# A change to a kernel

A Trainium2 kernel in Tile for eight cores. Each change is traced through the code before it is run; then its result is given, and at the end why.

## The inputs

From the reference program:

~~~python
D_MODEL = 1024
BATCH = 1
SEQ = 512
DEPTH = 1
GRID_W = 64
CTX_LEN = 256
N_HEADS = 8
QK_NOPE_DIM = 128
ROPE_DIM = 64
V_HEAD_DIM = 128
QK_HEAD_DIM = QK_NOPE_DIM + ROPE_DIM
Q_LORA_RANK = 256
KV_LORA_RANK = 128
ROPE_BASE = 10000.0
ATTN_SCALE = QK_HEAD_DIM ** -0.5
Q_BLOCK = 128
POOL_WINDOWS = (2, 4, 8, 16)
POOL_GROUPS = 4
POOL_WIDTH = D_MODEL
POOL_GROUP_DIM = POOL_WIDTH // POOL_GROUPS
N_BRANCHES = 2
KV_IN = KV_LORA_RANK + ROPE_DIM
Q_OFF = KV_IN
POOL_OFF = Q_OFF + Q_LORA_RANK
GATE_OFF = POOL_OFF + POOL_WIDTH
IN_WIDTH = GATE_OFF + N_BRANCHES * D_MODEL
PEER_HEADS = 8
N_KEYS = 128
N_EXPERTS = N_KEYS * N_KEYS
PEER_QDIM = 256
PEER_HALF = PEER_QDIM // 2
PEER_TOPK = 16
TOKEN_CHUNK = 128
EPS = 1e-6
kernel_name = "hybrid_mla_pool_peer_dit_block"
_drawn_inputs = setup_float32
def setup_float32(seed: int = 0) -> dict:
    key = jax.random.key(0)
    ks = jax.random.split(key, 22)
    f32 = jnp.float32
    def nrm(k, shape, scale):
        return jax.random.normal(k, shape, f32) * scale
    def gain(k, shape):
        return 1.0 + 0.1 * jax.random.normal(k, shape, f32)
    return {
        "x": nrm(ks[0], (BATCH, SEQ, D_MODEL), 1.0),
        "c": nrm(ks[1], (BATCH, D_MODEL), 1.0),
        "ctx": nrm(ks[2], (BATCH, CTX_LEN, D_MODEL), 1.0),
        "c_ctx": nrm(ks[3], (D_MODEL,), 1.0),
        "w_ada": nrm(ks[4], (DEPTH, D_MODEL, 6 * D_MODEL), 0.5 * D_MODEL ** -0.5),
        "b_ada": nrm(ks[5], (DEPTH, 6 * D_MODEL), 0.01),
        "g_mix_pre": gain(ks[6], (DEPTH, D_MODEL)),
        "g_mix_post": gain(ks[7], (DEPTH, D_MODEL)),
        "g_ffn_pre": gain(ks[8], (DEPTH, D_MODEL)),
        "g_ffn_post": gain(ks[9], (DEPTH, D_MODEL)),
        "w_in": nrm(ks[10], (DEPTH, D_MODEL, IN_WIDTH), D_MODEL ** -0.5),
        "g_q_lora": gain(ks[11], (DEPTH, Q_LORA_RANK)),
        "w_uq": nrm(ks[12], (DEPTH, Q_LORA_RANK, N_HEADS * QK_HEAD_DIM), Q_LORA_RANK ** -0.5),
        "g_kv_lora": gain(ks[13], (DEPTH, KV_LORA_RANK)),
        "w_ukv": nrm(ks[14], (DEPTH, KV_LORA_RANK, N_HEADS * (QK_NOPE_DIM + V_HEAD_DIM)), KV_LORA_RANK ** -0.5),
        "w_pool": nrm(ks[15], (DEPTH, POOL_GROUPS, POOL_GROUP_DIM, POOL_GROUP_DIM), POOL_GROUP_DIM ** -0.5),
        "pool_scale": gain(ks[16], (DEPTH, POOL_WIDTH)),
        "w_out": nrm(ks[17], (DEPTH, D_MODEL, D_MODEL), D_MODEL ** -0.5),
        "peer_wq": nrm(ks[18], (DEPTH, D_MODEL, PEER_HEADS * PEER_QDIM), D_MODEL ** -0.5),
        "peer_keys": nrm(ks[19], (DEPTH, 2, N_KEYS, PEER_HALF), PEER_HALF ** -0.5),
        "peer_u": nrm(ks[20], (DEPTH, N_EXPERTS, D_MODEL), D_MODEL ** -0.5),
        "peer_v": nrm(ks[21], (DEPTH, N_EXPERTS, D_MODEL), D_MODEL ** -0.5),
    }
def setup_float32(seed=0):
    import zlib
    import numpy as np
    out = dict(_drawn_inputs(seed))
    spreads = {}
    factors = {'g_q_lora': 3.154}
    for name, (base, spread) in spreads.items():
        noise = np.random.default_rng([zlib.crc32(name.encode()), seed]).standard_normal(out[name].shape)
        drawn = base * np.exp(spread * noise) if base else spread * noise
        out[name] = __import__('jax').numpy.asarray(drawn.astype(out[name].dtype))
    for name, factor in factors.items():
        out[name] = (out[name] * factor).astype(out[name].dtype)
    return out
def setup_inputs():
    return {k: jnp.asarray(v).astype(jnp.bfloat16) for k, v in setup_float32(0).items()}
~~~

## The kernel

This version passes the check below. Parts that the changes do not touch are left out, as marked.

~~~python
import numpy as np
import ml_dtypes
import concourse.bass as bass
import concourse.tile as tile
from concourse import mybir
from concourse.masks import make_identity
from contextlib import ExitStack
BF = mybir.dt.bfloat16
F32 = mybir.dt.float32
I32 = mybir.dt.int32
AF = mybir.ActivationFunctionType
OP = mybir.AluOpType
# ... lines 13 to 16 left out
KB = 1024
# ... lines 18 to 23 left out
def _tables():
# ... lines 25 to 32 left out
    band = np.zeros((4, 512, 512), np.float32)
# ... lines 34 to 41 left out
    cso = np.zeros((8, 96, 128), np.float32)
# ... lines 43 to 49 left out
def kernel(tc, ins, outs):
    nc = tc.nc
    out = outs[0]
    V, S, P, T, SY = nc.vector, nc.scalar, nc.gpsimd, nc.tensor, nc.sync
    cso_np, csT_np, band_np, code_np = _tables()
    NC_ = len(code_np)
    cso_d = nc.inline_tensor(cso_np, name="cs_c")
    csT_d = nc.inline_tensor(csT_np, name="csT_c")
    band_d = nc.inline_tensor(band_np.astype(ml_dtypes.bfloat16), name="band_c")
# ... lines 59 to 61 left out
    with ExitStack() as st:
        cst = st.enter_context(tc.tile_pool(name="cst", bufs=1))
        wk = st.enter_context(tc.tile_pool(name="wk", bufs=2))
        main = st.enter_context(tc.tile_pool(name="main", bufs=1))
        psum = st.enter_context(tc.tile_pool(name="psum", bufs=4, space=bass.MemoryType.PSUM))
        def ps(name="ps"):
            return psum.tile([128, 512], F32, tag="ps", bufs=4, name=name)
        def psb(name="psb"):
            return psum.tile([128, 1024], BF, tag="ps", bufs=4, name=name)
        def ps2(name="ps2"):
            return psum.tile([128, 1024], F32, tag="s2", bufs=2, name=name)
        def rsqrt(o, ss, eng=P, np_=128):
            w = ss.shape[-1]
            v = wk.tile([128, 8], F32, tag="rsv", bufs=4, name="rsv")
            eng.tensor_scalar(v[:np_, :w], ss, EPS, None, OP.add)
            P.tensor_tensor(o, v[:np_, :w], mhalf[:np_, :w], OP.pow)
        def exchange(pairs, **kw):
            with tc.collective(replica_groups=GROUPS, shared_outs=[o for o, _ in pairs], sems=1) as c:
                n = 0
                for o, i in pairs:
                    n += c.remote_dma_broadcast_einops(o, i, remote_sem=c.sems[0], **kw)
                c.wait_inc(c.sems[0], n, acquire=[o for o, _ in pairs])
        order = ExitStack()
        E = mybir.EngineType
        order.enter_context(tc.manual_schedule(engines={E.PE, E.Activation, E.DVE, E.SP}))
        cc = cst.tile([128, 2, 8], BF, name="cc")
        S.dma_start(cc[:, 0, :], ins["c"][0, :].rearrange("(p k) -> p k", p=128))
# ... lines 89 to 98 stand in the diff
        SY.dma_start(w_ada1[:], wav[:, :, bass.ds(pid * 256, 256)])
# ... lines 100 to 109 stand in the diff
        make_identity(nc, ident[:])
        P.dma_start(grow[32:80, :], ins["b_ada"][0].rearrange("(k p) -> k p", p=128))
        for i, n in enumerate(("g_mix_pre", "g_ffn_pre", "g_mix_post", "g_ffn_post")):
            P.dma_start(grow[8 * i:8 * i + 8, :], ins[n][0].rearrange("(k p) -> k p", p=128))
        P.dma_start(grow[80:81, :], ins["g_kv_lora"][0:1, :])
        P.dma_start(grow[81:83, :], ins["g_q_lora"][0].rearrange("(k p) -> k p", p=128))
        mhalf = cst.tile([128, 8], F32, name="mhalf")
        P.memset(mhalf[:], -0.5)
        onesb = cst.tile([128, 128], BF, name="onesb")
        P.memset(onesb[:], 1.0)
        identf = cst.tile([128, 128], F32, name="identf")
        make_identity(nc, identf[:])
        epst = cst.tile([128, 1], F32, name="epst")
        P.memset(epst[:], EPS)
        heat = main.tile([128, 512], BF, offset=20 * KB, name="heat")
        V.memset(heat[:], 0.0)
        sst = cst.tile([128, 16], F32, name="sst")
        V.memset(sst[:], 0.0)
# ... lines 128 to 133 stand in the diff
                T.matmul(ph[:], lhsT=heat[:, 0:128], rhs=heat[:], start=True, stop=True)
        ccf = cst.tile([128, 2, 8], F32, name="ccf")
        S.activation(ccf[:], cc[:], AF.Tanh, scale=0.5)
        V.tensor_scalar(ccf[:], ccf[:], 0.5, 0.5, OP.mult, OP.add)
# ... lines 138 to 144 left out
        for b in range(2):
            for k in range(8):
                T.matmul(pm[:, 4 * b:4 * b + 4], lhsT=w_ada1[:, k, 128 * b:128 * b + 128], rhs=csil[:, k, :], start=k == 0, stop=k == 7)
# ... lines 148 to 150 left out
        V.tensor_add(my1[:, 0:4].rearrange("p (b c) -> p b c", c=2), mt[:], pmv[:, :, 2:4])
        mod1 = cst.tile([128, 8, 4], F32, name="mod1")
        exchange([(mod1[:], my1[:, 0:4])], repeat="R p f -> S p R f")
# ... lines 154 to 159 stand in the diff
        w_pool = cst.tile([128, 2, 128], BF, name="w_pool")
        wpv = ins["w_pool"][0, bass.ds(pid // 2, 1), :, bass.ds((pid % 2) * 128, 128)]
        SY.dma_start(w_pool[:], wpv.rearrange("o (k p) d -> p (o k) d", p=128))
        w_uq = cst.tile([128, 2, 256], BF, name="w_uq")
        SY.dma_start(w_uq[:, :, 0:192], ins["w_uq"][0].rearrange("(k p) n -> p k n", p=128)[:, :, bass.ds(pid * 192, 192)])
        w_ukv = cst.tile([128, 256], BF, name="w_ukv")
# ... lines 166 to 175 stand in the diff
            return d
        junk = wk.tile([128, 1024], BF, tag="junkA", bufs=1, name="junkA")
        S.activation(junk[:96], xo[:], AF.Square, scale=1.0 / 32, accum_out=sst[:96, 4:5])
        rsqrt(rst[:96, 4:5], sst[:96, 4:5], V, 96)
        krs = w_in[:, :, 128:192].rearrange("p k (a b f) -> p k a b f", a=2, b=2)
        rot = w_in[:, :, 448:512].rearrange("p k (a b f) -> p k a b f", a=2, b=2)
        S.mul(rot[:, :, :, 0, :], krs[:, :, :, 1, :], -1.0)
        S.copy(rot[:, :, :, 1, :], krs[:, :, :, 0, :])
# ... lines 184 to 203 left out
        pp = ps("pp")
        for h in range(2):
            ks = slice(4 * h, 4 * h + 4)
            pv = pto[:, 512 * h:512 * h + 384].rearrange("p (k s t) -> p k s t", k=4, s=3)
            V.tensor_mul(xot[:, ks], pv, am1[:, ks].unsqueeze(3).broadcast_to([128, 4, 3, 32]))
            V.tensor_add(xo3[:, ks], xot[:, ks], m1[:, ks].unsqueeze(3).broadcast_to([128, 4, 3, 32]))
# ... lines 210 to 217 stand in the diff
        square_x(0)
        square_x(1)
        kvn = main.tile([96, 512], BF, offset=118 * KB, name="kvn")
        junk = wk.tile([128, 256], BF, tag="junkB", bufs=2, name="junkB")
        S.activation(junk[:96, :128], pp[:96, 0:128], AF.Square, scale=128 ** -0.5, accum_out=sst[:96, 6:7])
        junk = wk.tile([128, 256], BF, tag="junkB", bufs=2, name="junkB")
        S.activation(junk[:96, :], pp[:96, 192:448], AF.Square, scale=1.0 / 16, accum_out=sst[:96, 7:8])
        tr = cst.tile([96, 2, 64], F32, name="tr")
        V.tensor_mul(tr[:, 0], pp[:96, 128:192], cso[:, 0:64])
        V.tensor_mul(tr[:, 1], pp[:96, 448:512], cso[:, 64:128])
        rsqrt(rst[:96, 6:8], sst[:96, 6:8], V, 96)
        V.tensor_add(kvn[:, 128:256].rearrange("p (a f) -> p a f", a=2), tr[:, 0:1].broadcast_to([96, 2, 64]), tr[:, 1:2].broadcast_to([96, 2, 64]))
# ... lines 230 to 244 stand in the diff
        T.matmul(pt[:, 96:192], lhsT=kvn[:, 128:256], rhs=ident[:96, :96], start=True, stop=True)
        for q in range(2):
            T.matmul(pt[:, 192 + 64 * q:256 + 64 * q], lhsT=kvn[:, 256 + 128 * q:384 + 128 * q], rhs=dq[:96, 0:64], start=True, stop=True)
        V.tensor_copy(lat[:, 96:192], pt[:, 96:192])
        V.tensor_scalar(lat[:, 256:320], pt[:, 256:320], gv[:, 82:83], None, OP.mult)
        S.mul(lat[:, 0:96], pt[:, 0:96], gv[:, 80:81])
        S.mul(lat[:, 192:256], pt[:, 192:256], gv[:, 81:82])
        kvT = main.tile([128, 8, 96], BF, offset=98 * KB, name="kvT")
# ... lines 253 to 272 stand in the diff
            for j in range(4):
                T.matmul(pt[:, 128 * j:128 * j + 128], lhsT=xs[:, j, 128 * k:128 * k + 128], rhs=dx[j][:], start=True, stop=True)
            if k % 2:
                S.activation(hT[:, k, :], pt[:], AF.Identity, bias=m1[:, k, 0:1], scale=am1[:, k, 0:1])
            else:
                V.tensor_scalar(hT[:, k, :], pt[:], am1[:, k, 0:1], m1[:, k, 0:1], OP.mult, OP.add)
# ... lines 279 to 284 stand in the diff
        w_out = main.tile([128, 8, 1024], BF, offset=134 * KB, name="w_out")
        wov = ins["w_out"][0].rearrange("(k p) n -> p k n", p=128)
        for i in range(8):
            SY.dma_start(w_out[:, i, :], wov[:, i, :])
        keys = cst.tile([128, 2, 128], BF, name="keys")
        SY.dma_start(keys[:], ins["peer_keys"][0].rearrange("p n c -> n p c"))
        uv = ins["peer_u"][0].rearrange("(e p) d -> p e d", p=128)
        uoff = [68, 70, 72, 82, 84, 86, 88, 74, 76, 78, 80, 90, 92, 94, 96, 98]
        ust = []
        def uload(n):
            for e in range(len(ust), n):
                u = main.tile([128, 1024], BF, offset=uoff[e] * KB, name=f"ust{e}")
# ... lines 297 to 302 stand in the diff
        qn = cst.tile([128, 512], BF, name="qn")
        qr = cst.tile([128, 512], BF, name="qr")
        vv = cst.tile([128, 6, 128], BF, name="vv")
        pq = ps("pq2")
        for k in range(2):
            T.matmul(pq[:], lhsT=w_uq[:, k, 128:256], rhs=cqv[:, k], start=k == 0, stop=k == 1)
        V.tensor_mul(qr[:], pq[:], cs_ch[:])
        pq = ps("pq")
# ... lines 311 to 317 left out
        def values():
            for js in ((0, 1, 2, 3), (4, 5)):
                pv = ps("pv")
                for i, j in enumerate(js):
                    T.matmul(pv[:, 128 * i:128 * i + 128], lhsT=kvf[:, 128 * j:128 * j + 128], rhs=w_ukv[:, 128:256], start=True, stop=True)
                S.copy(vv[:, js[0]:js[-1] + 1, :], pv[:, :128 * len(js)].rearrange("p (j d) -> p j d", d=128))
        spv, pbs, pTs = {}, {}, {}
        def score(j):
            sp = ps2("sp")
            for hh in range(2):
                o = sp[:, 512 * hh:512 * hh + 384]
                T.matmul(o, lhsT=qn[:, 128 * j:128 * j + 128], rhs=knT[:, 384 * hh:384 * hh + 384], start=True, stop=False)
# ... lines 330 to 356 stand in the diff
            for k in range(8):
                T.matmul(pg[:], lhsT=w_g[:, k, 128 * i:128 * i + 128], rhs=hT[:, k, :], start=k == 0, stop=k == 7)
            S.activation(gts[:, i], pg[:], AF.Tanh, scale=0.5)
            sc_ = (0.5, 0.5) if i == 0 else (psh[:], psh[:])
            P.tensor_scalar(gts[:, i], gts[:, i], sc_[0], sc_[1], OP.mult, OP.add)
        xp = main.tile([128, 4, 128], BF, offset=19 * KB, name="xp")
        def pool_in():
            pp = ps("pxp")
# ... lines 365 to 368 left out
        merged = main.tile([128, 4 * KB // 2], BF, offset=32 * KB, name="merged")
        yp = main.tile([128, 512], F32, offset=21 * KB, name="yp")
        def pool_out():
            pyp = ps("pyp")
            for j in range(4):
                src = [(j, 3 if j == 0 else 4 if j == 3 else 1)] + ([(j - 1, 0)] if j else []) + ([(j + 1, 2)] if j < 3 else [])
                for n, (i, b) in enumerate(src):
                    T.matmul(pyp[:, 128 * j:128 * j + 128], lhsT=xp[:, i, :], rhs=band[:, b, :], start=n == 0, stop=n == len(src) - 1)
            V.tensor_mul(yp[:], pyp[:], gts[:, 1])
# ... lines 378 to 382 left out
        scale_p(1)
        flip(0)
        score(2)
# ... lines 386 to 397 stand in the diff
                T.matmul(pm[:, 4 * b:4 * b + 4], lhsT=w_ada2[:, k, 128 * b:128 * b + 128], rhs=csil[:, k, :], start=k == 0, stop=k == 7)
        pmv = pm[:, 0:16].rearrange("p (b c) -> p b c", c=4)
# ... lines 400 to 416 stand in the diff
            w = main.tile([128, 8, 512], BF, offset=(32 + 8 * i) * KB, name=f"wq{i}")
            for h in range(4):
# ... lines 419 to 427 stand in the diff
            for k in range(8):
                T.transpose(pt[:, 128 * k:128 * k + 128], ust[e][:, 128 * k:128 * k + 128], ident[:])
            (V.tensor_copy if eng is V else eng.copy)(uT[:, e], pt[:].rearrange("p (k n) -> p k n", k=8))
        xrT = cst.tile([128, 8, 64], BF, name="xrT")
        pt = psb("ptx")
        for k in range(8):
            T.transpose(pt[:, 64 * k:64 * k + 64], xo[0:64, 128 * k:128 * k + 128], ident[:64, :64])
        V.tensor_copy(xrT[:], pt[:, 0:512].rearrange("p (k t) -> p k t", k=8))
        uflip(0, S)
        m2 = cst.tile([128, 32], F32, name="m2")
        am = cst.tile([128, 8], F32, name="am")
        gg = cst.tile([128, 2, 8], F32, name="gg")
        V.tensor_add(m2[:], mod2[:].rearrange("p r b -> p (r b)"), gv[:, 48:80])
        V.scalar_tensor_tensor(am[:], m2[:, 16:24], 1.0, gv[:, 8:16], OP.add, OP.mult)
        V.tensor_mul(gg[:, 0], m2[:, 0:8], gv[:, 16:24])
        V.tensor_mul(gg[:, 1], m2[:, 24:32], gv[:, 24:32])
# ... lines 444 to 458 stand in the diff
            r = cst.tile([128, 2, 64], F32, name=name)
# ... lines 460 to 497 stand in the diff
        P.iota(iot[:], [[1, 128]], base=0, channel_multiplier=0)
        V.tensor_add(i2[:], ident[:, 0:64], ident[:, 64:128])
        pt = psb("ptk")
        for p in range(2):
            T.transpose(pt[:, 128 * p:128 * p + 128], keys[:, p, :], ident[:])
        V.tensor_copy(keyT[:], pt[:, 0:256].rearrange("p (a n) -> p a n", a=2))
        quad = cst.tile([128, 4, 32], F32, name="quad")
        V.tensor_add(quad[:, 0, :], identf[:, 0:32], identf[:, 32:64])
# ... lines 506 to 532 stand in the diff
        def query(c):
            pq = ps("pqq")
            for i in range(2):
                for g in range(2):
                    ii = 8 * g + 2 * c + i
                    w = wqs[ii // 4][:, :, 128 * (ii % 4):128 * (ii % 4) + 128]
                    o = pq[:, 128 * i + 64 * g:128 * i + 64 * g + 64]
                    for src in (hf, hfl):
                        for k in range(8):
                            T.matmul(o, lhsT=w[:, k, :], rhs=src[:, k, :], start=src is hf and k == 0, stop=src is hfl and k == 7)
            S.copy(qT[:, 2 * c:2 * c + 2], pq[:, 0:256].rearrange("p (i g t) -> p i g t", i=2, g=2))
        def top16(c):
            pq = ps("psq")
            for i in range(2):
                T.matmul(pq[:, 128 * i:128 * i + 128], lhsT=qT[:, 2 * c + i].rearrange("p g t -> p (g t)"), rhs=keyT[:, i, :], start=True, stop=True)
            ii = (2 * c, 2 * c + 1)
            V.scalar_tensor_tensor(sc[:, 2 * c:2 * c + 2].bitcast(I32), pq[:, 0:256].bitcast(I32).rearrange("p (i n) -> p i n", i=2), -128,
                                   iot[:].unsqueeze(1).broadcast_to([128, 2, 128]), OP.bitwise_and, OP.bitwise_or)
            for i in ii:
                V.max(tv[:, i, 0:8], sc[:, i, :])
            for i in ii:
# ... lines 554 to 583 stand in the diff
        for i in range(5):
            n = 16 // (i + 1)
            V.tensor_add(cand[:, :, o:o + n], tv4[:, :, 0, i:i + 1].broadcast_to([128, 4, n]), tv4[:, :, 1, 0:n])
            o += n
        V.tensor_add(cand[:, :, o:o + 6].rearrange("p h (a b) -> p h a b", a=3), tv4[:, :, 0, 5:8].unsqueeze(3).broadcast_to([128, 4, 3, 2]),
                     tv4[:, :, 1, 0:2].unsqueeze(2).broadcast_to([128, 4, 3, 2]))
        V.tensor_add(cand[:, :, o + 6:o + 14], tv4[:, :, 0, 8:16], tv4[:, :, 1, 0:1].broadcast_to([128, 4, 8]))
# ... lines 591 to 614 left out
        for p in range(2):
# ... lines 616 to 620 left out
            with nc.allow_low_precision("one nonzero term, integers up to 127 are exact in bf16"):
                V.tensor_reduce(ab[:, p].rearrange("p (h k) -> p h k", h=4), eqt, AX.X, OP.add)
            for g in range(2):
                sl = slice(64 * g, 64 * g + 64)
                V.tensor_copy(bd[sl, p, g, :], ab[sl, p])
        V.tensor_reduce(sm[:, 0], ex[:], AX.X, OP.add)
        V.reciprocal(sm[:, 1], sm[:, 0])
# ... lines 628 to 642 stand in the diff
        iop = iob[:].rearrange("p (n two) -> p n two", two=2).unsqueeze(1).broadcast_to([128, 8, 64, 2])
        gr = []
        for h in range(2):
            gs = main.tile([128, 8, 16, 32], BF, offset=(106 + 8 * h) * KB, name=f"gs{h}")
            for c in range(4):
                def col(a):
                    t0 = 32 * h + 8 * c
# ... lines 650 to 657 left out
                for hh in range(2):
                    pg = ps("pG")
                    for u in range(4):
                        T.matmul(pg[:, 128 * u:128 * u + 128], lhsT=o2f[:, 4 * hh + u, :], rhs=o1f[:, 4 * hh + u, :], start=True, stop=True)
                    t0 = 8 * c + 4 * hh
                    S.copy(gs[:, :, :, t0:t0 + 4], pg[:].rearrange("p (u s i) -> p s i u", u=4, s=8))
                if h == 0 or c < 2:
                    hidden(10 + 4 * h + c)
            g = main.tile([128, 8, 16, 32], BF, offset=(90 + 8 * h) * KB, name=f"gr{h}")
            exchange([(g[:].rearrange("p s i t -> p s (i t)"), gs[:].rearrange("p s i t -> p s (i t)"))], rearrange="R p S f -> S p R f")
# ... lines 668 to 719 stand in the diff
~~~

## The check

Each version is built for the chip and then run in the instruction-level simulator with its race detector on. The run must end, and the outputs must be finite and agree with the reference within bounds. A version can fail by a data race, a semaphore race, a deadlock, NaN or inf, wrong values, a read of memory that it has not written, or a refusal by the build. The simulator fills memory that was never written with NaN and refuses most reads of bytes that still belong to an earlier tile. Tile gives a tile its slot at its first write; tiles of one tag take their slots in the order in which the code first writes them, while other ready work may be reordered; a deadlock over slots is found when the kernel is built.

## Change 1, to the kernel above

~~~diff
--- before.py
+++ after.py
@@ -89,10 +89,9 @@
         S.dma_start(cc[:, 1, :], ins["c_ctx"][:].rearrange("(p k) -> p k", p=128))
         w_in = main.tile([128, 8, 512], BF, offset=74 * KB, name="w_in")
         wiv = ins["w_in"][0].rearrange("(k p) n -> p k n", p=128)
-        def load_in(i):
-            SY.dma_start(w_in[:, 2 * i:2 * i + 2, 0:448], wiv[:, 2 * i:2 * i + 2, 0:448])
-        load_in(0)
-        load_in(1)
+        def load_in(i, eng=SY):
+            eng.dma_start(w_in[:, 2 * i:2 * i + 2, 0:448], wiv[:, 2 * i:2 * i + 2, 0:448])
+        load_in(0, S)
         pid = SY.partition_id()
         wav = ins["w_ada"][0].rearrange("(p k) n -> p k n", p=128)
         w_ada1 = main.tile([128, 8, 256], BF, offset=114 * KB, name="w_ada1")
@@ -100,10 +99,9 @@
         xo = main.tile([96, 1024], BF, offset=6 * KB, name="xo")
         SY.dma_start(xo[0:64, :], ins["x"][0, bass.ds(pid * 64, 64), :])
         SY.dma_start(xo[64:96, :], ins["ctx"][0, bass.ds(pid * 32, 32), :])
-        load_in(2)
-        load_in(3)
+        for i in range(1, 4):
+            load_in(i)
         cso = cst.tile([96, 128], F32, name="cso")
-        SY.dma_start(cso[:], cso_d[bass.ds(pid, 1), :, :].rearrange("o p f -> (o p) f"))
         my1 = main.tile([128, 2 * KB // 4], F32, offset=106 * KB, name="my1")
         grow = cst.tile([83, 128], BF, name="grow")
         ident = cst.tile([128, 128], BF, name="ident")
@@ -128,6 +126,7 @@
         mx4 = cst.tile([128, 4, 4], F32, name="mx4")
         V.memset(mx4[:], 0.0)
         rst = cst.tile([128, 16], F32, name="rst")
+        S.activation(rst[:, 15:16], sst[:, 15:16], AF.Tanh)
         def warm_pe(n):
             ph = ps("ph")
             for _ in range(n):
@@ -154,6 +153,7 @@
         xs = main.tile([128, 4, 1024], BF, offset=106 * KB, name="xs")
         for j in range(4):
             SY.dma_start(xs[:, j, :], ins["x"][0, 128 * j:128 * j + 128, :])
+        SY.dma_start(cso[:], cso_d[bass.ds(pid, 1), :, :].rearrange("o p f -> (o p) f"))
         w_xp = main.tile([128, 8, 256], BF, offset=28 * KB, name="w_xp")
         for i in range(2):
             SY.dma_start(w_xp[:, 4 * i:4 * i + 4, :], wiv[:, 4 * i:4 * i + 4, bass.ds((pid // 2) * 256 + 448, 256)])
@@ -166,10 +166,6 @@
         SY.dma_start(w_ukv[:], ins["w_ukv"][0, :, bass.ds(pid * 256, 256)])
         cs_ch = main.tile([128, 512], F32, offset=4 * KB, name="cs_ch")
         SY.dma_start(cs_ch[:], csT_d[:, :])
-        band = main.tile([128, 5, 128], BF, offset=0, name="band")
-        SY.dma_start(band[:], band_d[bass.ds(pid // 2, 1), :, :].rearrange("o p t -> p o t"))
-        psc = cst.tile([128, 1], BF, name="psc")
-        SY.dma_start(psc[:], ins["pool_scale"][0, bass.ds(pid * 128, 128)].rearrange("(p o) -> p o", o=1))
         def diag(src, n=128):
             d = wk.tile([128, 128], BF, tag="diag", bufs=6, name="diag")
             V.tensor_scalar(d[:n, :n], ident[:n, :n], src, None, OP.mult)
@@ -210,8 +206,8 @@
             for k in range(4 * h, 4 * h + 4):
                 T.matmul(pp[:96, :], lhsT=xoT[:, k, :], rhs=w_in[:, k, :], start=k == 0, stop=k == 7)
         def square_x(j):
-            junk = wk.tile([128, 1024], BF, tag="junkV" if j % 2 else "junkA", bufs=1, name="junk")
-            if j % 2:
+            junk = wk.tile([128, 1024], BF, tag="junkV" if j == 1 else "junkA", bufs=1, name="junk")
+            if j == 1:
                 V.scalar_tensor_tensor(junk[:], xs[:, j, :], 1.0 / 1024, xs[:, j, :], OP.mult, OP.mult, accum_out=sst[:, j:j + 1])
             else:
                 S.activation(junk[:], xs[:, j, :], AF.Square, scale=1.0 / 32, accum_out=sst[:, j:j + 1])
@@ -230,15 +226,16 @@
         V.tensor_copy(kvn[:, 0:128], pp[:96, 0:128])
         S.copy(kvn[:, 256:512], pp[:96, 192:448])
         square_x(2)
+        dk = diag(rst[:96, 6:7], 96)
+        dq = diag(rst[:96, 7:8], 96)
         wxT = main.tile([128, 2, 8, 128], BF, offset=24 * KB, name="wxT")
         wp = main.tile([128, 8, 128], BF, offset=17 * KB, name="wp")
+        pwt = []
         for q in range(2):
             pt = psb("pwt")
             for k in range(8):
                 T.transpose(pt[:, 128 * k:128 * k + 128], w_xp[:, k, 128 * q:128 * q + 128], ident[:])
-            (S.copy if q else V.tensor_copy)(wxT[:, q], pt[:].rearrange("p (k d) -> p k d", k=8))
-        dk = diag(rst[:96, 6:7], 96)
-        dq = diag(rst[:96, 7:8], 96)
+            pwt.append(pt)
         lat = main.tile([128, 4 * KB // 2], BF, offset=64 * KB, name="lat")
         pt = ps("pt2")
         T.matmul(pt[:, 0:96], lhsT=kvn[:, 0:128], rhs=dk[:96, :96], start=True, stop=True)
@@ -253,20 +250,21 @@
         kcT = main.tile([128, 8, 224], BF, offset=100 * KB, name="kcT")
         exchange([(kvT[:], lat[:, 0:96]), (kcT[:], lat[:, 96:320])], repeat="R p f -> S p R f")
         square_x(3)
+        for q in range(2):
+            V.tensor_copy(wxT[:, q], pwt[q][:].rearrange("p (k d) -> p k d", k=8))
         rsqrt(rst[:, 0:4], sst[:, 0:4], V)
         for m in range(2):
             pw = ps("pw")
             for k in range(4):
                 for q in range(2):
                     T.matmul(pw[:, 128 * k:128 * k + 128], lhsT=wxT[:, q, 4 * m + k, :], rhs=w_pool[:, q, :], start=q == 0, stop=q == 1)
-            (S.copy if m else V.tensor_copy)(wp[:, 4 * m:4 * m + 4, :], pw[:].rearrange("p (k c) -> p k c", k=4))
+            S.copy(wp[:, 4 * m:4 * m + 4, :], pw[:].rearrange("p (k c) -> p k c", k=4))
         kuq = w_uq[:, :, 128:192].rearrange("p k (a b f) -> p k a b f", a=2, b=2)
         ruq = w_uq[:, :, 192:256].rearrange("p k (a b f) -> p k a b f", a=2, b=2)
         P.tensor_scalar(ruq[:, :, :, 0, :], kuq[:, :, :, 1, :], -1.0, None, OP.mult)
         P.tensor_copy(ruq[:, :, :, 1, :], kuq[:, :, :, 0, :])
-        psh = cst.tile([128, 1], F32, name="psh")
-        P.tensor_scalar(psh[:], psc[:], 0.5, None, OP.mult)
         hT = main.tile([128, 8, 512], BF, offset=90 * KB, name="hT")
+        warm_pe(3)
         dx = [diag(rst[:, j:j + 1]) for j in range(4)]
         for k in range(8):
             pt = ps("pt")
@@ -279,6 +277,10 @@
         w_g = main.tile([128, 8, 256], BF, offset=64 * KB, name="w_g")
         for i in range(2):
             SY.dma_start(w_g[:, :, 128 * i:128 * i + 128], wiv[:, :, bass.ds(pid * 128 + 1472 + 1024 * i, 128)])
+        band = main.tile([128, 5, 128], BF, offset=0, name="band")
+        SY.dma_start(band[:], band_d[bass.ds(pid // 2, 1), :, :].rearrange("o p t -> p o t"))
+        psc = cst.tile([128, 1], BF, name="psc")
+        SY.dma_start(psc[:], ins["pool_scale"][0, bass.ds(pid * 128, 128)].rearrange("(p o) -> p o", o=1))
         w_ada2 = main.tile([128, 8, 512], BF, offset=118 * KB, name="w_ada2")
         for i in range(2):
             SY.dma_start(w_ada2[:, 4 * i:4 * i + 4, :], wav[:, 4 * i:4 * i + 4, bass.ds(pid * 512 + 2048, 512)])
@@ -297,6 +299,8 @@
                 SY.dma_start(u[:], uv[:, e, :])
                 ust.append(u)
         uload(6)
+        psh = cst.tile([128, 1], F32, name="psh")
+        P.tensor_scalar(psh[:], psc[:], 0.5, None, OP.mult)
         kvf = kvT[:].rearrange("p r t -> p (r t)")
         cqv = kcT[:, :, 96:224].rearrange("p r (a t) -> p a r t", a=2)
         knT = cst.tile([128, 768], BF, name="knT")
@@ -330,27 +334,31 @@
                 T.matmul(o, lhsT=qr[:, 128 * j:128 * j + 128], rhs=kcT[:, 4 * hh:4 * hh + 4, 0:96], start=False, stop=True)
             spv[j] = sp[:].rearrange("p (h n) -> p h n", h=2)[:, :, 0:384]
             V.tensor_reduce(mx4[:, j, 0:1], spv[j], AX.XY, OP.max, negate=True)
-            pb = pbs[j] = wk.tile([128, 2, 384], BF, tag="pb", bufs=2, name="pb")
+            pb = pbs[j] = wk.tile([128, 2, 384], BF, tag="pb", bufs=3, name="pb")
             S.activation(pb[:], spv[j], AF.Exp, bias=mx4[:, j, 0:1], scale=1.0, accum_out=mx4[:, j, 2:3])
         def scale_p(j):
             V.reciprocal(mx4[:, j, 3:4], mx4[:, j, 2:3])
             V.tensor_scalar(pbs[j][:], pbs[j][:], mx4[:, j, 3:4], None, OP.mult)
         def flip(j):
             pbf = pbs[j][:].rearrange("p h n -> p (h n)")
-            pt = psb("ptp")
+            pT = pTs[j] = wk.tile([128, 6, 128], BF, tag="pT", bufs=3, name="pT")
+            for h in range(2):
+                pt = psb("ptp")
+                for q in range(3):
+                    T.transpose(pt[:, 128 * q:128 * q + 128], pbf[:, 384 * h + 128 * q:384 * h + 128 * q + 128], ident[:])
+                (V.tensor_copy if h else S.copy)(pT[:, 3 * h:3 * h + 3], pt[:, 0:384].rearrange("p (q n) -> p q n", q=3))
+        pas = []
+        def attend(j):
+            if j in (0, 3):
+                pas.append(ps("pa"))
+            o = pas[-1][:, 128 * (j % 3):128 * (j % 3) + 128]
             for q in range(6):
-                T.transpose(pt[:, 128 * q:128 * q + 128], pbf[:, 128 * q:128 * q + 128], ident[:])
-            pT = pTs[j] = wk.tile([128, 6, 128], BF, tag="pT", bufs=2, name="pT")
-            S.copy(pT[:, 0:4], pt[:, 0:512].rearrange("p (q n) -> p q n", q=4))
-            V.tensor_copy(pT[:, 4:6], pt[:, 512:768].rearrange("p (q n) -> p q n", q=2))
-        def attend(j):
-            pa = ps("pa")
-            for q in range(6):
-                T.matmul(pa[:, 0:128], lhsT=vv[:, q, :], rhs=pTs[j][:, q, :], start=q == 0, stop=q == 5)
-            c = slice(128 * j, 128 * j + 128)
-            at = wk.tile([128, 128], F32, tag="at", bufs=2, name="at")
-            V.tensor_mul(at[:], pa[:, 0:128], gts[:, 0, c])
-            V.tensor_add(merged[:, c], at[:], yp[:, c])
+                T.matmul(o, lhsT=vv[:, q, :], rhs=pTs[j][:, q, :], start=q == 0, stop=q == 5)
+        def merge(j0, n):
+            c = slice(128 * j0, 128 * (j0 + n))
+            at = wk.tile([128, 384], F32, tag="at", bufs=1, name="at")
+            V.tensor_mul(at[:, :128 * n], pas[-1][:, :128 * n], gts[:, 0, c])
+            V.tensor_add(merged[:, c], at[:, :128 * n], yp[:, c])
         gts = main.tile([128, 2, 512], F32, offset=13 * KB, name="gts")
         def branch_gate(i):
             pg = ps("pgt")
@@ -386,12 +394,22 @@
         branch_gate(0)
         scale_p(2)
         flip(1)
+        attend(0)
         score(3)
+        attend(1)
         branch_gate(1)
         scale_p(3)
         flip(2)
         warm = cst.tile([128, 1], F32, name="warm")
         S.activation(warm[:], mx4[:, 3, 2:3], AF.Sqrt)
+        pool_out()
+        attend(2)
+        merge(0, 3)
+        flip(3)
+        attend(3)
+        merge(3, 1)
+        mT = cst.tile([128, 8, 64], BF, name="mT")
+        exchange([(mT[:], merged[:, 0:512])], rearrange="R p (S t) -> S p R t")
         pm = ps("pm2")
         for b in range(4):
             for k in range(8):
@@ -400,17 +418,9 @@
         mt2 = cst.tile([128, 4], F32, name="mt2")
         my2 = cst.tile([128, 4], F32, name="my2")
         mod2 = cst.tile([128, 8, 4], F32, name="mod2")
-        pool_out()
-        attend(0)
-        attend(1)
-        flip(3)
         V.tensor_copy(mt2[:], pmv[:, :, 0])
         V.tensor_add(my2[:], mt2[:], pmv[:, :, 2])
         exchange([(mod2[:], my2[:])], repeat="R p f -> S p R f")
-        attend(2)
-        attend(3)
-        mT = cst.tile([128, 8, 64], BF, name="mT")
-        exchange([(mT[:], merged[:, 0:512])], rearrange="R p (S t) -> S p R t")
         wqs = [None] * 4
         wqv = ins["peer_wq"][0].rearrange("(k p) n -> p k n", p=128)
         def load_wq(i):
@@ -419,9 +429,9 @@
                 SY.dma_start(w[:, 2 * h:2 * h + 2, :], wqv[:, 2 * h:2 * h + 2, 512 * i:512 * i + 512])
             wqs[i] = w
         load_wq(0)
+        uload(8)
         load_wq(2)
         uload(10)
-        load_wq(1)
         uT = main.tile([128, 16, 8, 128], BF, offset=0, name="uT")
         def uflip(e, eng=S):
             pt = psb("ptu")
@@ -444,15 +454,18 @@
         uflip(1, V)
         uflip(2, S)
         uflip(3, V)
-        py = ps("py")
-        for c in range(8):
-            for k in range(8):
-                T.matmul(py[:, 64 * c:64 * c + 64], lhsT=w_out[:, k, 128 * c:128 * c + 128], rhs=mT[:, k, :], start=k == 0, stop=k == 7)
+        pys = [ps(f"py{h}") for h in range(2)]
+        sq = wk.tile([128, 512], BF, tag="junkA", bufs=1, name="sq")
+        yg = main.tile([128, 8, 64], F32, offset=106 * KB, name="yg")
         def over_k(a):
-            return a.unsqueeze(2).broadcast_to([128, 8, 64])
-        def inv_rms(src, name):
-            sq = wk.tile([128, 512], BF, tag="junkA", bufs=1, name="sq")
-            S.activation(sq[:], src, AF.Square, scale=1.0 / 32)
+            return a.unsqueeze(2).broadcast_to([128, a.shape[1], 64])
+        for h in range(2):
+            for c in range(4):
+                for k in range(8):
+                    T.matmul(pys[h][:, 64 * c:64 * c + 64], lhsT=w_out[:, k, 512 * h + 128 * c:512 * h + 128 * c + 128], rhs=mT[:, k, :], start=k == 0, stop=k == 7)
+            S.activation(sq[:, 256 * h:256 * h + 256], pys[h][:, 0:256], AF.Square, scale=1.0 / 32)
+            V.tensor_mul(yg[:, 4 * h:4 * h + 4], pys[h][:, 0:256].rearrange("p (k t) -> p k t", k=4), over_k(gg[:, 0, 4 * h:4 * h + 4]))
+        def inv_rms(sq, name):
             pss = ps2("pss")
             for k in range(8):
                 T.matmul(pss[:, 0:64], lhsT=onesb[:], rhs=sq[:, 64 * k:64 * k + 64], start=k == 0, stop=k == 7)
@@ -460,38 +473,39 @@
             S.activation(r[:, 0], pss[:, 0:64], AF.Sqrt, bias=epst[:])
             V.reciprocal(r[:, 1], r[:, 0])
             return r[:, 1].unsqueeze(1).broadcast_to([128, 8, 64])
-        pyv = py[:].rearrange("p (k t) -> p k t", k=8)
-        yg = main.tile([128, 8, 64], F32, offset=106 * KB, name="yg")
-        V.tensor_mul(yg[:], pyv, over_k(gg[:, 0]))
-        r1 = inv_rms(py[:], "r1")
+        r1 = inv_rms(sq, "r1")
         uflip(4)
         uflip(5)
         xm = cst.tile([128, 8, 64], F32, name="xm")
         V.tensor_mul(xm[:], yg[:], r1)
         V.tensor_add(xm[:], xm[:], xrT[:])
         xa = main.tile([128, 8, 64], F32, offset=108 * KB, name="xa")
+        sq2 = wk.tile([128, 512], BF, tag="junkV", bufs=1, name="sq2")
+        S.activation(sq2[:], xm[:].rearrange("p k t -> p (k t)"), AF.Square, scale=1.0 / 32)
         V.tensor_mul(xa[:], xm[:], over_k(am[:]))
-        r2 = inv_rms(xm[:].rearrange("p k t -> p (k t)"), "r2")
+        r2 = inv_rms(sq2, "r2")
         uflip(6)
         hf = cst.tile([128, 8, 64], BF, name="hf")
+        hfs = main.tile([128, 8, 64], BF, offset=40 * KB, name="hfs")
         hfl = cst.tile([128, 8, 64], BF, name="hfl")
         hft = main.tile([128, 8, 64], F32, offset=110 * KB, name="hft")
         V.tensor_mul(hft[:], xa[:], r2)
-        V.tensor_add(hf[:], hft[:], over_k(m2[:, 8:16]))
+        V.tensor_add(hfs[:], hft[:], over_k(m2[:, 8:16]))
+        V.tensor_copy(hf[:], hfs[:])
         hfa = main.tile([128, 8, 512], BF, offset=122 * KB, name="hfa")
         uflip(7)
         V.tensor_add(hft[:], hft[:], over_k(m2[:, 8:16]))
         V.tensor_sub(hfl[:], hft[:], hf[:])
-        exchange([(hfa[:], hf[:].rearrange("p k t -> p (k t)"))], repeat="R p f -> S p R f")
+        exchange([(hfa[:], hfs[:].rearrange("p k t -> p (k t)"))], repeat="R p f -> S p R f")
+        load_wq(1)
         load_wq(3)
-        uload(16)
         code = cst.tile([128, NC_], I32, name="code")
         SY.dma_start(code[:], code_d[:, :])
         r16 = cst.tile([128, 16, 16], BF, name="r16")
         SY.dma_start(r16[:], r16_d[:, :].rearrange("p (r k) -> p r k", r=16))
         iob = cst.tile([128, 128], BF, name="iob")
         SY.dma_start(iob[:], i128_d[:, :])
-        uflip(8)
+        uload(16)
         keyT = cst.tile([128, 2, 128], F32, name="keyT")
         iot = cst.tile([128, 128], I32, name="iot")
         i2 = cst.tile([128, 64], BF, name="i2")
@@ -506,27 +520,38 @@
         V.tensor_add(quad[:, 1, :], identf[:, 64:96], identf[:, 96:128])
         V.tensor_add(quad[:, 0, :], quad[:, 0, :], quad[:, 1, :])
         V.tensor_copy(quad[:, 1:4, :], quad[:, 0:1, :].broadcast_to([128, 3, 32]))
+        quad16 = cst.tile([64, 4, 16], F32, name="quad16")
+        V.tensor_add(quad16[:, 0, :], quad[:64, 0, 0:16], quad[:64, 0, 16:32])
+        V.tensor_copy(quad16[:, 1:4, :], quad16[:, 0:1, :].broadcast_to([64, 3, 16]))
         order.close()
         order.enter_context(tc.manual_schedule(engines={E.SP}))
-        xmr = main.tile([128, 2, 2, 4, 32], F32, offset=112 * KB, name="xmr")
-        xmv = xm[:].rearrange("p (dq c) (h t) -> p h c dq t", c=2, h=2)
-        for h in range(2):
+        xmr = main.tile([128, 512], F32, offset=112 * KB, name="xmr")
+        xmv = xm[:].rearrange("p (dq c) t -> p c dq t", c=2)
+        PIECES = ((0, 32), (32, 16), (48, 16))
+        xmrs, xmh, gtq = [], [], []
+        for t0, n in PIECES:
             for c in range(2):
-                P.tensor_copy(xmr[:, h, c], xmv[:, h, c])
-        xmh = cst.tile([128, 2, 256], F32, name="xmh")
+                v = xmr[:, 8 * t0 + 4 * n * c:8 * t0 + 4 * n * c + 4 * n]
+                P.tensor_copy(v.rearrange("p (a t) -> p a t", a=4), xmv[:, c, :, t0:t0 + n])
+                xmrs.append(v)
+            xmh.append(cst.tile([4 * n, 256], F32, name=f"xmh{t0}"))
         gl1 = cst.tile([128, 2, 4, 32], F32, name="gl1")
         P.tensor_copy(gl1[:], gg[:, 1].rearrange("p (dq c) -> p c dq", dq=4).unsqueeze(3).broadcast_to([128, 2, 4, 32]))
-        gtq = cst.tile([128, 256], F32, name="gtq")
+        gl2 = cst.tile([128, 2, 4, 16], F32, name="gl2")
+        P.tensor_copy(gl2[:], gl1[:, :, :, 0:16])
+        for n in (32, 16):
+            gtq.append(cst.tile([4 * n, 256], F32, name=f"gtq{n}"))
         def late_rows():
-            pg = ps("pgr")
-            for h in range(2):
+            for i, (t0, n) in enumerate(PIECES):
+                pg = ps("pgr")
                 for c in range(2):
-                    T.transpose(pg[:, 256 * h + 128 * c:256 * h + 128 * c + 128], xmr[:, h, c].rearrange("p a t -> p (a t)"), identf[:])
-            S.copy(xmh[:].rearrange("p h f -> p (h f)"), pg[:])
-            pg = ps("pgq")
-            for c in range(2):
-                T.matmul(pg[:, 128 * c:128 * c + 128], lhsT=gl1[:, c].rearrange("p a t -> p (a t)"), rhs=identf[:], start=True, stop=True)
-            S.copy(gtq[:], pg[:, 0:256])
+                    T.transpose(pg[:4 * n, 128 * c:128 * c + 128], xmrs[2 * i + c], identf[:])
+                S.copy(xmh[i][:], pg[:4 * n, 0:256])
+            for i, n in enumerate((32, 16)):
+                pg = ps("pgq")
+                for c in range(2):
+                    T.matmul(pg[:4 * n, 128 * c:128 * c + 128], lhsT=(gl1, gl2)[i][:, c].rearrange("p a t -> p (a t)"), rhs=identf[:], start=True, stop=True)
+                S.copy(gtq[i][:], pg[:4 * n, 0:256])
         qT = main.tile([128, 8, 2, 64], F32, offset=130 * KB, name="qT")
         sc = main.tile([128, 8, 128], F32, offset=134 * KB, name="sc")
         tv = main.tile([128, 8, 16], F32, offset=138 * KB, name="tv")
@@ -554,30 +579,34 @@
                 V.match_replace(sc[:, i, :], tv[:, i, 0:8], sc[:, i, :], -3.0e38)
             for i in ii:
                 V.max(tv[:, i, 8:16], sc[:, i, :])
+        acts = [main.tile([128, 4, 512], BF, offset=(74 + 4 * i) * KB, name=f"act{i}") for i in range(4)]
+        hfv = hfa[:].rearrange("p r (k j q) -> p k j r q", k=8, j=4)
+        def hidden(e):
+            pu = ps("pu")
+            for k in range(8):
+                T.matmul(pu[:], lhsT=uT[:, e, k, :], rhs=hfv[:, k], start=k == 0, stop=k == 7)
+            S.activation(acts[e // 4][:, e % 4, :], pu[:], AF.Gelu)
         query(0)
         query(1)
         top16(0)
-        for e in (9, 10):
-            uflip(e, S)
+        uflip(8, S)
+        top16(1)
+        uflip(9, S)
+        hidden(0)
+        hidden(1)
+        hidden(2)
         query(2)
-        top16(1)
         query(3)
         top16(2)
         top16(3)
         vws = []
         vvw = ins["peer_v"][0].rearrange("(e p) d -> p e d", p=128)
-        for i in range(4):
+        for i in (0, 2, 1, 3):
             w = main.tile([128, 4, 1024], BF, offset=(32 + 8 * i) * KB, name=f"vw{i}")
             for h in range(4):
                 SY.dma_start(w[:, h, :], vvw[:, 4 * i + h, :])
             vws.append(w)
-        act = main.tile([128, 16, 512], BF, offset=74 * KB, name="act")
-        hfv = hfa[:].rearrange("p r (k j q) -> p k j r q", k=8, j=4)
-        def hidden(e):
-            pu = ps("pu")
-            for k in range(8):
-                T.matmul(pu[:], lhsT=uT[:, e, k, :], rhs=hfv[:, k], start=k == 0, stop=k == 7)
-            S.activation(act[:, e, :], pu[:], AF.Gelu)
+        vws[1], vws[2] = vws[2], vws[1]
         tv4 = tv[:].rearrange("p (h two) k -> p h two k", two=2)
         cand = main.tile([128, 4, NC_], F32, offset=int(139.5 * KB), name="cand")
         o = 0
@@ -628,15 +657,13 @@
         for g in range(2):
             sl = slice(64 * g, 64 * g + 64)
             V.tensor_mul(bd[sl, 2, g, :].rearrange("p (h k) -> p h k", h=4), ex[sl], sm[sl, 1].unsqueeze(2).broadcast_to([64, 4, 16]))
-        for e in range(6):
+        for e in range(3, 9):
             hidden(e)
-            if e < 5:
-                uflip(11 + e, S)
+            uflip(7 + e, S)
         pr = ps("pr")
         for p in range(3):
             T.matmul(pr[:, 64 * p:64 * p + 64], lhsT=bd[:, p].rearrange("p g k -> p (g k)"), rhs=i2[:], start=True, stop=True)
-        for e in range(6, 10):
-            hidden(e)
+        hidden(9)
         late_rows()
         abg = main.tile([128, 3, 64, 2], BF, offset=148 * KB, name="abg")
         V.tensor_copy(abg[:], pr[:, 0:192].rearrange("p (a t) -> p a t", a=3).unsqueeze(3).broadcast_to([128, 3, 64, 2]))
@@ -668,52 +695,73 @@
             gr.append(g)
         def gate(h):
             for e in range(16):
-                av = act[:, e, 256 * h:256 * h + 256].rearrange("p (j r q) -> p j r q", j=2, r=8)
+                av = acts[e // 4][:, e % 4, 256 * h:256 * h + 256].rearrange("p (j r q) -> p j r q", j=2, r=8)
                 V.tensor_mul(av, av, gr[h][:, :, e, :].rearrange("p r (j q) -> p j r q", j=2))
-        fin8 = []
-        def expand(h, mid=None):
-            if h == 0:
-                a2, b2 = ps2("po0"), ps2("po1")
-                po = [a2[:, 0:512], a2[:, 512:1024], b2[:, 0:512], b2[:, 512:1024]]
+        order.close()
+        order.enter_context(tc.manual_schedule(engines={E.SP, E.PE}))
+        fin8 = {}
+        def send(i, vo):
+            n = PIECES[i][1]
+            f8 = fin8[i] = main.tile([4 * n, 8, 256], BF, offset=(106 + 4 * i) * KB, name=f"fin8{i}")
+            if i == 0:
+                exchange([(f8[32 * d:32 * d + 32], vo[:, :, 256 * d:256 * d + 256]) for d in range(4)], rearrange="R (S q) j f -> S (j q) R f")
             else:
-                po = [ps(f"po_{j}")[:] for j in range(4)]
+                exchange([(f8[16 * d:16 * d + 16], vo[:, 256 * d:256 * d + 256]) for d in range(4)], rearrange="R (S q) f -> S q R f")
+        def expand_first():
+            a2, b2 = ps2("po0"), ps2("po1")
+            po = [a2[:, 0:512], a2[:, 512:1024], b2[:, 0:512], b2[:, 512:1024]]
             for e in range(16):
-                if e == 11 and mid:
-                    mid()
                 for j in range(2):
                     for dh in range(2):
-                        T.matmul(po[2 * j + dh], lhsT=act[:, e, 256 * h + 128 * j:256 * h + 128 * j + 128],
+                        T.matmul(po[2 * j + dh], lhsT=acts[e // 4][:, e % 4, 128 * j:128 * j + 128],
                                  rhs=vws[e // 4][:, e % 4, 512 * dh:512 * dh + 512], start=e == 0, stop=e == 15)
-            vo = main.tile([128, 2, 1024], BF, offset=(122 + 4 * h) * KB, name=f"vo{h}")
+            vo = main.tile([128, 2, 1024], BF, offset=122 * KB, name="vo0")
             for i in range(4):
-                (V.tensor_copy if i % 2 else S.copy)(vo[:, i // 2, 512 * (i % 2):512 * (i % 2) + 512], po[i])
-            f8 = main.tile([128, 8, 256], BF, offset=(106 + 4 * h) * KB, name=f"fin8{h}")
-            exchange([(f8[32 * d:32 * d + 32], vo[:, :, 256 * d:256 * d + 256]) for d in range(4)], rearrange="R (S q) j f -> S (j q) R f")
-            fin8.append(f8)
-        def group_rs(src, c, mat):
-            n = src.shape[-1]
-            jk = wk.tile([128, 512], BF, tag="junkA", bufs=1, name="jk")
-            S.activation(jk[:, :n], src, AF.Square, scale=1.0 / 32, accum_out=sst[:, c:c + 1])
-            pq = ps2("pss")
-            T.matmul(pq[:, 0:1], lhsT=mat[:].rearrange("p a t -> p (a t)"), rhs=sst[:, c:c + 1], start=True, stop=True)
-            rsqrt(rst[:, c:c + 1], pq[:, 0:1], V)
-        def finish(h):
+                (V.tensor_copy if i // 2 else S.copy)(vo[:, i // 2, 512 * (i % 2):512 * (i % 2) + 512], po[i])
+            send(0, vo)
+        def expand(i, at, mid):
+            j = i + 1
+            po = [ps(f"po{i}{dh}") for dh in range(2)]
+            for e in range(16):
+                if e == at:
+                    mid()
+                for dh in range(2):
+                    T.matmul(po[dh][:], lhsT=acts[e // 4][:, e % 4, 128 * j:128 * j + 128],
+                             rhs=vws[e // 4][:, e % 4, 512 * dh:512 * dh + 512], start=e == 0, stop=e == 15)
+            vo = main.tile([128, 1024], BF, offset=(124 + 2 * i) * KB, name=f"vo{i}")
+            for dh in range(2):
+                (V.tensor_copy if dh else S.copy)(vo[:, 512 * dh:512 * dh + 512], po[dh][:])
+            send(i, vo)
+        def finish(i):
+            t0, n = PIECES[i]
+            N = 4 * n
+            mat = (quad if n == 32 else quad16)[:].rearrange("p a t -> p (a t)")
             pf = ps2("pf")
             for r in range(8):
-                T.matmul(pf[:, 0:256], lhsT=ident[:], rhs=fin8[h][:, r, :], start=r == 0, stop=r == 7)
-            group_rs(pf[:, 0:256], 10 + h, quad)
-            fo = main.tile([128, 256], F32, offset=(138 + 2 * h) * KB, name=f"fo{h}")
-            V.scalar_tensor_tensor(fo[:], pf[:, 0:256], rst[:, 10 + h:11 + h], gtq[:], OP.mult, OP.mult)
-            fb = main.tile([128, 256], BF, offset=(139 + 2 * h) * KB, name=f"fb{h}")
-            V.tensor_add(fb[:], fo[:], xmh[:, h])
-            fin = main.tile([128, 8, 256], BF, offset=(130 + 4 * h) * KB, name=f"fin{h}")
+                T.matmul(pf[:N, 0:256], lhsT=ident[:N, :N], rhs=fin8[i][:, r, :], start=r == 0, stop=r == 7)
+            jk = wk.tile([128, 512], BF, tag="junkA", bufs=1, name="jk")
+            c = 10 + i
+            S.activation(jk[:N, 0:256], pf[:N, 0:256], AF.Square, scale=1.0 / 32, accum_out=sst[:N, c:c + 1])
+            pq = ps2("pss")
+            T.matmul(pq[:N, 0:1], lhsT=mat, rhs=sst[:N, c:c + 1], start=True, stop=True)
+            S.activation(rst[:N, c:c + 1], pq[:N, 0:1], AF.Sqrt, bias=epst[:N])
+            V.reciprocal(rst[:N, c:c + 1], rst[:N, c:c + 1])
+            fo = main.tile([N, 256], F32, offset=(138 + 2 * i) * KB, name=f"fo{i}")
+            V.scalar_tensor_tensor(fo[:], pf[:N, 0:256], rst[:N, c:c + 1], gtq[n == 16][:], OP.mult, OP.mult)
+            fb = main.tile([N, 256], BF, offset=(139 + 2 * i) * KB, name=f"fb{i}")
+            V.tensor_add(fb[:], fo[:], xmh[i][:])
+            fin = main.tile([N, 8, 256], BF, offset=(130, 144, 134)[i] * KB, name=f"fin{i}")
             exchange([(fin[:], fb[:])], repeat="R p f -> S p R f")
             ov = out[0].rearrange("(r t) (d f) -> d t r f", r=8, d=4)
             for dq in range(4):
-                (S if dq % 2 else SY).dma_start(ov[dq, 32 * h:32 * h + 32], fin[32 * dq:32 * dq + 32])
+                (S if dq % 2 else SY).dma_start(ov[dq, t0:t0 + n], fin[n * dq:n * dq + n])
         gate(0)
-        expand(0)
+        expand_first()
         gate(1)
-        expand(1, lambda: finish(0))
-        finish(1)
+        expand(1, 10, lambda: finish(0))
+        expand(2, 8, lambda: finish(1))
+        pw = ps2("ph")
+        for _ in range(11):
+            T.matmul(pw[:, 0:512], lhsT=vws[0][:, 0, 0:128], rhs=vws[0][:, 0, 0:512], start=True, stop=True)
+        finish(2)
         order.close()
~~~

### Trace

1. The hunks, in order.
   - Loads: `load_in(0, S)` goes to the ACT queue, pieces 1 to 3 follow `xo`, and `cso` is loaded after `xs`. A dummy Tanh writes `rst[:, 15:16]`.
   - `band`, `psc` and `psh` move later.
   - `square_x(3)` goes to ACT with `junkA`. `dk`/`dq` come earlier. The two `pwt` banks are evacuated later, by DVE. `warm_pe(3)` is added.
   - Attention: `pb` and `pT` get 3 slots, `flip` uses two banks, `attend` packs three results into one `pa` bank, `merge` is new, and the `mT` exchange precedes `mod2`.
   - `load_wq(1)` and the uloads move. `py` is split into two banks. `sq2` and `hfs` (40 KB) are new.
   - `quad16`, `PIECES`, `xmrs` and `gl2` are new, and `gtq` becomes a list of two tiles. `act` becomes four tiles, and hidden/uflip are reordered.
   - The tail has three pieces, with PE in program order.

2. Early loads. Does anything read `cso` before its moved DMA? The printed reads are `tr[:, 0]` and `tr[:, 1]`, both after it. `xs` (106–114 KB) waits for `my1` (106–108), which is released by the `mod1` exchange. That exchange does not need `cso`, so there is no cycle. The Tanh reads `sst[:, 15:16]` after `V.memset(sst[:], 0.0)`.

3. `psc` and `psh`. The first read of `psh` is in `branch_gate(1)`, and its write stands after `uload(6)`, earlier in the code. The SP order is `w_g`, `band`, `psc`, `w_ada2`. `w_g` at 64–68 KB waits for `lat`, which the latent exchange releases. `band` is first read in `pool_out`.

4. PSUM slots with `pwt` held. Tag `ps` has four: `pp`, `pwt`0, `pwt`1, `pt2`. DVE runs in order, and its `lat` copies precede the `wxT` copies, so `pt2` must find a slot without `pwt` being freed. It is the fourth tile of the group, and `pp` has its last printed reads before `square_x(2)`. Earlier users sit partly in lines 184–203, which are left out; `pto` is consumed by `V.tensor_mul(xot...)` before `pp` is written. `pw` then takes freed slots, and its matmuls follow the `wxT` copies. `diag` has 6 slots, enough for dk, dq and four dx together.

5. `warm_pe(3)` reads `heat` at 20–21 KB. Printed neighbours are `wp` 17–19, `xp` 19–20, `yp` 21–23 and `wxT` 24–28. None touches that kilobyte, and `uT` at 0–32 comes much later. Any overlay in the lines left out cannot be judged.

6. Attention slots. `pT` for j=3 takes the slot of j=0, whose reader `attend(0)` stands before `score(3)`. `pb` for j=3 takes the slot of j=0, last read in `flip(0)`. `pa` is held from `attend(0)` to `merge(0, 3)`, leaving three `ps` slots for `ptp`, `pgt` and `pyp`. Each of those has its reader before the next need, so no wait turns back on itself. `values()` must have been called before old line 386, because the printed lines between there and the old `attend(0)` do not call it.

7. Three groups in one `pa` bank. `start=q == 0` of `attend(1)` clears the bank's written-bits. Does that damage `attend(0)`? The Trainium skill's PSUM page says only bits are cleared, not data. Group 0 had already ended at `q == 5`, and columns 0–127 get no further matmul. `merge(0, 3)` reads 384 columns after `attend(2)`. `merge(3, 1)` reads columns 0–127 of the second bank, where `j % 3` is 0.

8. `merge` shapes: `at` is [128, 384] with one slot, and Tile makes its second write wait for the first tile's last use. `merged` is complete before the `mT` exchange. `load_wq(0)` at 32–40 KB comes after that exchange and waits for `merged`.

9. `py` split: h=0 covers w_out columns 0–511 into `pys[0]`, h=1 covers 512–1023. `sq` halves 0–255 and 256–511 are both written before `inv_rms` reads 64k slices. `over_k` uses `a.shape[1]`, which is 4 or 8. ACT and DVE both read `pys[h]`; Tile serialises a same-bank pair within a tensor.

10. `hfs` occupies 40–41 KB. Is wq1 (40–48) alive there? `load_wq(1)` now stands after the exchange that sends `hfs`. `query(0)` and `query(1)` use ii 0–3 and 8–11, hence wq0 and wq2; wq1 is first read by `query(2)`. The `vw` order 0, 2, 1, 3 fits the releases, and `vws[1], vws[2] = vws[2], vws[1]` restores the index.

11. `acts` over `ust`. act0 (74–78) covers ust7 and ust8; `uflip(8)` precedes `hidden(0)`. act1 (78–82) covers ust9 and ust10; the loop gives hidden(3), uflip(10), hidden(4), so act1's first write follows. act2 and act3 cover ust3 to ust6, which were flipped earlier. The last trip is hidden(8), uflip(15). Hidden indices are 0–2, 3–8, 9, then 10–13 and 14–15: all sixteen, each after its uflip.

12. `xmr` pieces: starts `8 * t0 + 4 * n * c` are 0, 128, 256, 320, 384, 448, with lengths 128, 128, then 64 four times. That is 512 in all, without overlap. Transposes give [4n, 128] per c, row dq·n+t, column 128c+p, which agrees with feature 256dq+128c+p. `quad16` sums columns 0–15 and 16–31, giving 1 where p%16 equals t; its matrix is [64, 64].

13. Token order: `(k j q)` with j=4 and q=16 makes local token 16j+q. Piece 0 is j=0,1 (tokens 0–31), `expand(1)` uses j=2 (32–47), `expand(2)` j=3 (48–63). `R (S q) f -> S q R f` gives 16 rows per d into `f8[16 * d:16 * d + 16]`, matching `fin[n * dq:n * dq + n]`.

14. Tail addresses: vo 122–126, 126–128, 128–130; fin8 106–110, 110–114, 114–118; fin 130–134, 144–148, 134–138; fo/fb within 138–143.5. They are disjoint among themselves. `abg` at 148 is not touched. Older owners are released by earlier readers.

15. Tail order on PE. Can in-order PE lock? `finish(0)` at e=10 of `expand(1)` waits for sends after `expand_first`, which every core reaches without piece 1. Tag `s2`: po0 and po1 are freed by the `vo` copies before pf and pss take them. `ps` holds po10, po11, po20, po21. `ph` of 11 matmuls needs one freed `s2` slot and reads live `vws[0]`. ACT and DVE are free to reorder here.

16. Finish operands: `ident[:N, :N]` with [N, 256] is legal; the DVE op has one PSUM tensor; Sqrt with `epst` bias then reciprocal equals the former power. `sst` columns 10–12 are accumulator outputs.

17. Space: `pb`, `pT`, `at`, `xmh`, `gtq` and `gl2` grow by about 6 KiB; the total cannot be formed with tiles left out.

18. No fault was found on the printed lines. The riskiest new access is act0 and act1 over staged `ust` tiles, closed by `uflip(8, S)` before `hidden(0)` and by hidden(3)/uflip(10) before `hidden(4)`. Next is the held `pwt` pair, closed by four `ps` slots. The forecast is a pass, with residual doubt over space and hidden overlays.

Verdict before the run: it passes the check (chance of passing: 77 in 100).

### Result

The version passed the check.

## Why change 1 passed

A near version deadlocked:

~~~text
concourse.bass_interp.DeadlockException: Deadlock detected!
Tile act_1013 (needed by I-1195, InstActivation from kernel.py::588) is waiting for a slot of tag 'offset=75776 bytes=16384 bufs=1 align_bytes=32' of pool 'main' (bufs=1); live tiles on the bytes of that tag's free slots: ust10_962.
Tile gr0_1713 (needed by I-1714, InstRemoteDMABroadcastHostgenTriggerAnt from kernel.py::79) is waiting for a slot of tag 'offset=92160 bytes=8192 bufs=1 align_bytes=32' of pool 'main' (bufs=1); live tiles on the bytes of that tag's free slots: ust11_964, ust12_966, ust13_968, ust14_970.
[cut]
~~~

From that version to this one:

~~~diff
--- before.py
+++ after.py
@@ -580,5 +580,5 @@
             for i in ii:
                 V.max(tv[:, i, 8:16], sc[:, i, :])
-        act = main.tile([128, 16, 512], BF, offset=74 * KB, name="act")
+        acts = [main.tile([128, 4, 512], BF, offset=(74 + 4 * i) * KB, name=f"act{i}") for i in range(4)]
         hfv = hfa[:].rearrange("p r (k j q) -> p k j r q", k=8, j=4)
         def hidden(e):
@@ -586,5 +586,5 @@
             for k in range(8):
                 T.matmul(pu[:], lhsT=uT[:, e, k, :], rhs=hfv[:, k], start=k == 0, stop=k == 7)
-            S.activation(act[:, e, :], pu[:], AF.Gelu)
+            S.activation(acts[e // 4][:, e % 4, :], pu[:], AF.Gelu)
         query(0)
         query(1)
@@ -696,5 +696,5 @@
         def gate(h):
             for e in range(16):
-                av = act[:, e, 256 * h:256 * h + 256].rearrange("p (j r q) -> p j r q", j=2, r=8)
+                av = acts[e // 4][:, e % 4, 256 * h:256 * h + 256].rearrange("p (j r q) -> p j r q", j=2, r=8)
                 V.tensor_mul(av, av, gr[h][:, :, e, :].rearrange("p r (j q) -> p j r q", j=2))
         order.close()
@@ -714,5 +714,5 @@
                 for j in range(2):
                     for dh in range(2):
-                        T.matmul(po[2 * j + dh], lhsT=act[:, e, 128 * j:128 * j + 128],
+                        T.matmul(po[2 * j + dh], lhsT=acts[e // 4][:, e % 4, 128 * j:128 * j + 128],
                                  rhs=vws[e // 4][:, e % 4, 512 * dh:512 * dh + 512], start=e == 0, stop=e == 15)
             vo = main.tile([128, 2, 1024], BF, offset=122 * KB, name="vo0")
@@ -727,5 +727,5 @@
                     mid()
                 for dh in range(2):
-                    T.matmul(po[dh][:], lhsT=act[:, e, 128 * j:128 * j + 128],
+                    T.matmul(po[dh][:], lhsT=acts[e // 4][:, e % 4, 128 * j:128 * j + 128],
                              rhs=vws[e // 4][:, e % 4, 512 * dh:512 * dh + 512], start=e == 0, stop=e == 15)
             vo = main.tile([128, 1024], BF, offset=(124 + 2 * i) * KB, name=f"vo{i}")
~~~

The place most easily broken is the gelu output laid over the staged expert rows. Each `ust` tile is 2 KB: offsets 74, 76, 78 and 80 hold ust7 to ust10. The new order runs `hidden(0)` to `hidden(2)` when only `uflip(8, S)` and `uflip(9, S)` have joined the earlier flips; ust10 is flipped inside the later loop, after `hidden(3)`.

The near version had one `act` tile, 16384 bytes at 75776, so its first Gelu needed 74 to 90 KB at once, ust10 at 80 KB included. Its message says so: `act_1013` waits, live tile `ust10_962`. ust10 is released by the transposes of `uflip(10, S)`, which stand after `hidden(3)` in the code. The printed message does not name the second edge, but the code gives it: tag `ps` has four slots, first written in code order. The `pu` tiles of `hidden(0)` to `hidden(3)` hold all four until Gelus that write `act` have read them, and the `ptu` tile of `uflip(10, S)` needs one of those slots. `gr0` waiting on ust11 to ust14 is likely the stalled tail.

The rule, from the message and the stated slot behaviour: a tile takes all its bytes at its first write. Here `acts = [main.tile([128, 4, 512], BF, offset=(74 + 4 * i) * KB` splits them. act0 (74–78) needs only ust7 and ust8, both flipped before `hidden(0)`. act1 (78–82) is first written by `hidden(4)`, after `uflip(10, S)`; act2 and act3 cover 82–90, ust3 to ust6, flipped earlier.

On a chip. No chip run of this version is shown, and a pass in the simulator leaves that open.

The trace in hindsight. The forecast was right, and step 11 decided it: it matched each act tile's bytes to the flips before its first write, which is what the near version got wrong.

Step 15's "ACT and DVE are free to reorder here" holds for Tile's scheduling: `manual_schedule(engines={E.SP, E.PE})` leaves their order to Tile, although the built queues are strict FIFO.

Step 4 is false in saying that `pto` is consumed before `pp` is written: the `pp` matmuls stand inside the `for h in range(2):` loop, so those of h=0 come before the `V.tensor_mul` that reads the second half of `pto`. The slot argument survives, because `pto` comes from `ps2`, tag `s2`, and holds none of the four `ps` slots.

Steps 2 to 5 rest partly on left-out lines (184 to 203 for `pto`, the owners around `heat`), and step 6 infers where `values()` is called. Step 17 formed no space total. The result settles these doubts for the simulator: slots, space and heat overlays hold.

To carry over. When work is moved earlier onto a tile overlaid on staged buffers, list every buffer under the whole tile and check that each one's last reader precedes the tile's first write; splitting the tile narrows that list.
